# A change to a kernel

A Trainium2 kernel in Tile for eight cores. Each change is traced through the code before it is run; then its result is given, and at the end why.

## The inputs

From the reference program:

~~~python
D_MODEL = 1024
BATCH = 1
SEQ = 256
DEPTH = 2
GRID_W = 64
CTX_LEN = 256
N_EVEN = (DEPTH + 1) // 2
N_ODD = DEPTH // 2
EPS = 1e-6
A_CH = D_MODEL // 2
CONV_K = 31
B_CH = D_MODEL // 2
B_HEADS = 8
B_HD = B_CH // B_HEADS
CHUNK = 128
IN_E = 2 * A_CH + 2 * B_CH
QK_NOPE = 128
QK_ROPE = 64
V_HD = 128
MLA_HEADS = D_MODEL // V_HD
Q_RANK = 384
KV_RANK = 256
IN_O = Q_RANK + KV_RANK + QK_ROPE
ROPE_AXIS = QK_ROPE // 2
ROPE_FREQS = ROPE_AXIS // 2
ROPE_BASE = 10000.0
Q_BLOCK = 128
ATTN_SCALE = (QK_NOPE + QK_ROPE) ** -0.5
D_FF = 2816
N_EXPERTS = 8
TOP_K = 2
D_EXPERT = 3584
kernel_name = 'hybrid_conv_gmlp_mla_moe_dit'
_drawn_inputs = setup_float32
def setup_float32(seed: int = 0) -> dict:
    key = jax.random.key(0)
    ks = iter(jax.random.split(key, 64))
    def nrm(shape, s=1.0):
        return jax.random.normal(next(ks), shape, jnp.float32) * s
    def gain(shape):
        return 1.0 + nrm(shape, 0.02)
    D = D_MODEL
    return {
        'x': nrm((BATCH, SEQ, D)),
        'c': nrm((BATCH, D)),
        'ctx': nrm((BATCH, CTX_LEN, D)),
        'c_ctx': nrm((D,)),
        'w_ada': nrm((DEPTH, D, 6 * D), 0.5 * D ** -0.5),
        'b_ada': nrm((DEPTH, 6 * D), 0.02),
        'norm_g': gain((DEPTH, 2, D)),
        'e_w_in': nrm((N_EVEN, D, IN_E), D ** -0.5),
        'e_conv_w': nrm((N_EVEN, CONV_K, A_CH), CONV_K ** -0.5),
        'e_conv_b': nrm((N_EVEN, A_CH), 0.02),
        'e_ln_a_g': gain((N_EVEN, A_CH)),
        'e_ln_a_b': nrm((N_EVEN, A_CH), 0.02),
        'e_ln_v_g': gain((N_EVEN, B_CH)),
        'e_ln_v_b': nrm((N_EVEN, B_CH), 0.02),
        'e_w_s': nrm((N_EVEN, B_HEADS, CHUNK, CHUNK), CHUNK ** -0.5),
        'e_b_s': gain((N_EVEN, B_HEADS, CHUNK)),
        'e_w_out': nrm((N_EVEN, A_CH + B_CH, D), (A_CH + B_CH) ** -0.5),
        'e_ffn_w1': nrm((N_EVEN, D, D_FF), D ** -0.5),
        'e_ffn_w3': nrm((N_EVEN, D, D_FF), D ** -0.5),
        'e_ffn_w2': nrm((N_EVEN, D_FF, D), D_FF ** -0.5),
        'o_w_in': nrm((N_ODD, D, IN_O), D ** -0.5),
        'o_g_q': gain((N_ODD, Q_RANK)),
        'o_g_kv': gain((N_ODD, KV_RANK)),
        'o_w_uq': nrm((N_ODD, Q_RANK, MLA_HEADS * (QK_NOPE + QK_ROPE)), Q_RANK ** -0.5),
        'o_w_ukv': nrm((N_ODD, KV_RANK, MLA_HEADS * (QK_NOPE + V_HD)), KV_RANK ** -0.5),
        'o_w_o': nrm((N_ODD, MLA_HEADS * V_HD, D), (MLA_HEADS * V_HD) ** -0.5),
        'o_router': nrm((N_ODD, D, N_EXPERTS), D ** -0.5),
        'o_exp_w1': nrm((N_ODD, N_EXPERTS, D, D_EXPERT), D ** -0.5),
        'o_exp_w3': nrm((N_ODD, N_EXPERTS, D, D_EXPERT), D ** -0.5),
        'o_exp_w2': nrm((N_ODD, N_EXPERTS, D_EXPERT, D), D_EXPERT ** -0.5),
        'final_g': gain((D,)),
    }
def setup_float32(seed=0):
    import zlib
    import numpy as np
    out = dict(_drawn_inputs(seed))
    spreads = {}
    factors = {'ctx': 2.992,
     'norm_g': 3.029,
     'e_conv_b': 8.0,
     'e_ln_a_g': 22.596,
     'e_ln_a_b': 25.029,
     'e_ln_v_g': 8.0,
     'e_ln_v_b': 8.0,
     'e_b_s': 8.0,
     'o_g_q': 8.0,
     'o_g_kv': 8.0,
     'final_g': 19.71}
    for name, (base, spread) in spreads.items():
        noise = np.random.default_rng([zlib.crc32(name.encode()), seed]).standard_normal(out[name].shape)
        drawn = base * np.exp(spread * noise) if base else spread * noise
        out[name] = __import__('jax').numpy.asarray(drawn.astype(out[name].dtype))
    for name, factor in factors.items():
        out[name] = (out[name] * factor).astype(out[name].dtype)
    return out
def setup_inputs():
    return {k: jnp.asarray(v).astype(jnp.bfloat16) for k, v in setup_float32(0).items()}
~~~

## The kernel

This version passes the check below. Parts that the changes do not touch are left out, as marked.

~~~python
import numpy as np
import ml_dtypes
import concourse.bass as bass
from concourse import mybir
from concourse.dve_ops import TENSOR_MUL_SAT
FP = mybir.dt.float32
BF = mybir.dt.bfloat16
F16 = mybir.dt.float16
I32 = mybir.dt.int32
U32 = mybir.dt.uint32
A = mybir.AluOpType
AF = mybir.ActivationFunctionType
AX = mybir.AxisListType.X
EPS = 1e-6
ALL8 = ("core_a", "core_b", "hbm")
def input_shard_spec():
    s = {}
    s["x"] = (None, ALL8, None)
    s["ctx"] = (None, ALL8, None)
    s["c"] = (None, ALL8)
    s["c_ctx"] = (ALL8,)
    s["w_ada"] = (None, ALL8, None)
# ... lines 23 to 36 left out
def _consts():
# ... lines 38 to 53 left out
    C = np.cos(ang)
    S = np.sin(ang)
# ... lines 56 to 63 left out
    kt[:, 0:32, 64:128] = Sg.reshape(8, 32, 64)
    return bf[:, :768].astype(ml_dtypes.bfloat16), f[:, :512].copy(), kt.reshape(512, 128)
def kernel(tc, ins, outs, dbg=None):
    with tc.sbuf_pool(name="com", bufs=1) as com, tc.sbuf_pool(name="sm", bufs=1) as sm, \
            tc.sbuf_pool(name="X", bufs=1) as X:
        _body(tc, ins, outs, com, sm, X, dbg)
def _body(tc, ins, outs, com, sm, X, dbg):
# ... lines 71 to 73 left out
    V, S, T, G, Q = nc.vector, nc.scalar, nc.tensor, nc.gpsimd, nc.sync
# ... lines 75 to 77 left out
    PS = lambda shape, dt=FP: pp.tile(shape, dt, name="b", tag="b")
    eps_t = sm.tile([128, 1], FP, name="eps_t")
    V.memset(eps_t[:], EPS)
    def table(f):
        dmy = sm.tile([128, 1], FP, name="dmy", tag="dmy", bufs=1)
        S.activation(dmy[:], eps_t[:], f)
    def rsqrt_a(src, scale, n, tag, then=None, bias=True):
        q_ = sm.tile([128, n], FP, name=f"rs_y{tag}")
        y = sm.tile([128, n], FP, name=f"rs_w{tag}")
        S.activation(q_[:], src, AF.Sqrt, scale=scale, bias=eps_t[:] if bias else 0.0)
        if then is not None:
            table(then)
        V.reciprocal(y[:], q_[:])
        return y
    def warm(n):
        ps = PS([128, 512])
        for _ in range(n):
            T.matmul(ps[:], idh[:], iot[:], start=True, stop=True)
    hist = []
    gates = []
    def gate(inst):
        gates[:] = [inst]
    flight = [1300000]
    def bulk(out, in_):
        dd = Q.dma_start(out=out, in_=in_)
        if gates:
            g = gates.pop()
            tc.add_manual_dep(dd.ins, g.ins.name,
# ... lines 106 to 110 left out
        for h, hn in reversed(hist):
            left -= hn
            if left < 0:
                tc.add_manual_dep(dd.ins, h.ins.name,
# ... lines 115 to 118 left out
    XS = (0, 43008, 86016)
    XW = 129024
    rE0 = com.tile([128, 8, 32], FP, name="rE0")
    rE1 = com.tile([128, 8, 64], FP, name="rE1")
    rE1b = com.tile([128, 8, 64], FP, name="rE1b")
    rSt = com.tile([128, 8, 8], FP, name="rSt")
    HT = com.tile([128, 8, 512], F16, name="HT")
    HT2 = HT
    recA = com.tile([128, 8, 32], F16, name="recA")
    L = com.tile([128, 8, 64], F16, name="L")
    recF = com.tile([128, 4, 1024], F16, name="recF")
    recL = com.tile([128, 8, 288], F16, name="recL")
    recX = com.tile([128, 2, 128], FP, name="recX")
    RT = com.tile([128, 2, 18], FP, name="RT")
    recY = recF[:].bitcast(BF).rearrange("p b c -> p (b c)").rearrange("p (R f) -> p R f", R=8)
    H = HT[:].rearrange("p R f -> p (R f)")[:, 0:2048].rearrange("p (a c) -> p a c", a=2)
    rZ = com.tile([128, 8, 2], FP, name="rZ")
    GRP = [list(range(8))]
    xT = sm.tile([128, 512], BF, name="xT")
    cT = sm.tile([128, 2], BF, name="cT")
    wada = X.tile([128, 2, 6144], BF, name="wada", offset=XS[1])
# ... lines 140 to 144 left out
    cb = sm.tile([128, 768], BF, name="cb")
    cf = sm.tile([128, 512], FP, name="cf")
    ktab = sm.tile([128, 128], FP, name="ktab")
    prow = X.tile([128, 128], BF, name="prow", offset=XW + 13440)
    mrow = X.tile([48, 128], BF, name="mrow", offset=XW + 13952)
    ex = {}
    def load_expert(e, s, part=None):
        base = XS[s] + (e % 2) * 22528
        if e % 2 == 0:
            o13, o2 = base, base + 14336
        else:
            o13, o2 = base + 6144, base
        if e not in ex:
            ex[e] = [X.tile([128, 8, 2, 448], BF, name=f"ex13_{e}", offset=o13), None, None]
        if part not in (1, "w2", "t"):
            w13 = ex[e][0]
            for i in {"a": (0, 1), "b": (2, 3), "a0": (0,), "a1": (1,)}.get(part, (0, 1, 2, 3)):
                hf, j = divmod(i, 2)
                for n in (("o_exp_w1", "o_exp_w3")[j],):
                    bulk(w13[:, hf * 4:hf * 4 + 4, j ^ (e % 2), :],
                         ins[n][0, e, hf * 512:hf * 512 + 512, :].rearrange("(k p) c -> p k c", p=128))
        if part == "t":
            bulk(ex[e][1][:, 2], ins["o_exp_w2"][0, e, 256:384, :])
        if part in (None, 1, "w2"):
            wt = ex[("t", e // 2)] if e % 2 else X.tile([128, 1024], BF, name=f"ext{e}", offset=XS[s] + 20480)
            ex[("t", e // 2)] = wt
            w2 = X.tile([128, 3, 1024], BF, name=f"ex2_{e}", offset=o2)
            bulk(w2[:, 0:2], ins["o_exp_w2"][0, e, 0:256, :].rearrange("(j p) c -> p j c", p=128))
            if part != "w2":
                bulk(w2[:, 2], ins["o_exp_w2"][0, e, 256:384, :])
            if e % 2 == 0:
                for j in range(2):
                    bulk(wt[j * 64:j * 64 + 64, :], ins["o_exp_w2"][0, e + j, 384:448, :])
            ex[e][1:] = [w2, wt]
    owin = X.tile([128, 8, 704], BF, name="owin", offset=XW)
    wuq = X.tile([128, 3, 192], BF, name="wuq", offset=XW + 11264)
    wukv = X.tile([128, 2, 256], BF, name="wukv", offset=XW + 12416)
    grow = sm.tile([5, 128], BF, name="grow")
    iot = sm.tile([128, 512], F16, name="iot")
    apad_ = X.tile([128, 288], F16, name="apad", offset=XW + 19456)
    apad = apad_
    engines_all = {mybir.EngineType.PE, mybir.EngineType.Activation, mybir.EngineType.DVE, mybir.EngineType.Pool, mybir.EngineType.SP}
    with tc.collective(replica_groups=GRP, sems=19,
                       shared_outs=[t[:] for t in (rE0, rE1, rE1b, rSt, HT, recA, L, recF, recL, recX, RT, rZ)]) as cc, \
            tc.manual_schedule(engines=engines_all):
        sems = list(cc.sems)
        def send(dsts, srcs, pat):
            s = sems.pop(0)
            n = 0
            for d, m in zip(dsts, srcs):
                n += cc.remote_dma_broadcast_einops(d, m, remote_sem=s, **pat)
            return lambda: cc.wait_inc(s, n, acquire=list(dsts))
        AGP = dict(repeat="R p f -> S p R f")
        A2A = dict(rearrange="R p S f -> S p R f")
        AGT = dict(repeat="R (a i) c -> S (R i) a c", sizes=dict(a=2, i=16))
        Q.dma_start(out=cT[:, 0:1], in_=ins["c"][0:1, :].rearrange("o p -> p o"))
        S.dma_start(out=cT[:, 1:2], in_=ins["c_ctx"][:].rearrange("(p o) -> p o", o=1))
        Q.dma_start(out=wada[:, 0, 0:1024], in_=wa_src[:, 0, 0:1024])
        S.dma_start(out=xT[0:32, :], in_=ins["x"][0, :, 0:512])
        G.dma_start(out=prow[0:96, :], in_=ins["b_ada"].rearrange("l (v p) -> (l v) p", p=128))
        Q.dma_start(out=wada[:, 0, 1024:2048], in_=wa_src[:, 0, 1024:2048])
        S.dma_start(out=xT[64:96, :], in_=ins["x"][0, :, 512:1024])
        G.dma_start(out=prow[96:128, :], in_=ins["norm_g"].rearrange("l n (k p) -> (l n k) p", p=128))
        G.dma_start(out=mrow[0:31, 0:64], in_=ins["e_conv_w"][0])
        G.dma_start(out=mrow[31:32, 0:64], in_=ins["e_conv_b"][:, :])
        G.dma_start(out=mrow[32:40, 0:64], in_=ins["e_ln_a_g"].rearrange("o (R c) -> (o R) c", c=64))
        G.dma_start(out=mrow[40:48, 0:64], in_=ins["e_ln_a_b"].rearrange("o (R c) -> (o R) c", c=64))
# ... lines 212 to 216 left out
        idh = sm.tile([128, 128], F16, name="idh")
        identf, J64 = cf[:, 0:128], cf[:, 128:256]
        win = X.tile([128, 8, 4, 64], BF, name="win", offset=XS[1] + 24576)
        wsr = X.tile([128, 128], BF, name="wsr", offset=XW + 13696)
        lvg = sm.tile([128, 2, 64], BF, name="lvg")
        bsb = sm.tile([128, 128], BF, name="bsb")
# ... lines 223 to 226 left out
        scT = sm.tile([128, 2], F16, name="scT")
        S.activation(scT[:], cT[:], AF.Silu)
        V.memset(apad_[:], 0.0)
        def ada_tiles(ps, c0, l, vs, w):
            for v in vs:
                for k in range(8):
                    T.matmul(ps[:, c0:c0 + w], wada[:, l, (v * 8 + k) * 128:(v * 8 + k + 1) * 128], scT[:, 0:w], start=True, stop=True)
                    c0 += w
        pa = PS([128, 32])
        ada_tiles(pa, 0, 0, (0, 1), 2)
        sE0 = sm.tile([128, 32], FP, name="sE0")
        V.tensor_copy(sE0[:], pa[:])
        w_E0 = send([rE0[:]], [sE0[:]], AGP)
        V.tensor_copy(idh[:], ident)
        pt = PS([128, 1024], BF)
        T.transpose(pt[:, 0:128], prow[:], ident)
        parT = sm.tile([128, 128], FP, name="parT")
# ... lines 244 to 249 left out
        def mod_tables(tag, sh, sc, l, vs, n):
            t0 = sm.tile([128, 8, 2], FP, name=f"mt{tag}")
            Gm = sm.tile([128, 4, 2, 2], FP, name=f"mg{tag}")
            Sh = sm.tile([128, 4, 2, 2], FP, name=f"ms{tag}")
            V.tensor_tensor(t0[:], sc, bc2(bada1[:, l, vs[1], :]), op=A.add)
            V.tensor_tensor(kg(Gm[:]), gk(t0[:]), gk(bc2(ng[:, l, n, :])), op=A.mult)
            V.tensor_tensor(kg(Sh[:]), gk(sh), gk(bc2(bada[:, l, vs[0], :])), op=A.add)
            return Gm, Sh
        b1_ = sm.tile([128, 96], FP, name="bada1")
        V.tensor_scalar_add(b1_[:], parT[:, 0:96], 1.0)
        bada1 = b1_[:].rearrange("p (l v k) -> p l v k", l=2, v=6)
        def rstd_of(xin, tag, then=None):
            junk = X.tile([128, 512], BF, name=f"junk{tag}", offset=XW + 14336)
            ss = sm.tile([128, 2], FP, name=f"ss{tag}")
            n = 1 if tag == "n0" else 2
            w = 512 // n
            for h in range(n):
                S.activation(junk[:, h * w:h * w + w], xin[:, h * w:h * w + w], AF.Square, accum_out=ss[:, h:h + 1])
            if tag == "n0":
                table(AF.Sqrt)
            p1 = PS([128, 1])
            for h in range(n):
                T.matmul(p1[:], J64, ss[:, h:h + 1], start=(h == 0), stop=(h == n - 1))
            return rsqrt_a(p1[:], -2.0, 1, tag, then)
        def resid(x, tm, ps, gt, prev):
            hs = [slice(h * 256, h * 256 + 256) for h in range(2)]
            for cs in hs:
                V.tensor_tensor(tm[:, cs], ps[:, cs], gt[:, cs], op=A.mult)
            for cs in hs:
                V.tensor_tensor(x[:, cs], tm[:, cs], prev[:, cs], op=A.add)
        def norm_pre(xin, tag):
            rs = rstd_of(xin, tag)
            xn = X.tile([128, 512], F16, name=f"xn{tag}", offset=XW + 15360)
            pt = PS([128, 1024], F16)
            pt_ = PS([128, 1024], F16)
            V.tensor_scalar_mul(xn[:, 0:256], xin[:, 0:256], rs[:])
            S.activation(xn[:, 256:512], xin[:, 256:512], AF.Copy, scale=rs[:])
            for kk in range(4):
                T.transpose((pt if kk < 3 else pt_)[:, kk * 128:kk * 128 + 128], xn[:, kk * 128:kk * 128 + 128], idh[:])
            return pt, pt_
        last_pay = []
        def norm_mod(pt, tag, Gm, Sh, halves=1, after=None):
            hm = X.tile([128, 512], FP, name=f"hm{tag}", offset=XW + 16384)
            pay = X.tile([128, 512], F16, name=f"pay{tag}", offset=XW + 18432)
# ... lines 294 to 309 left out
        ada0 = sm.tile([128, 2, 8, 2], FP, name="ada0")
# ... lines 311 to 313 left out
        norm_mod(ptx, "n0", Gm0, Sh0, 2, lambda h, pay: w_HT.append(
            send([HT[:, :, h * 256:h * 256 + 256]], [pay[:, h * 256:h * 256 + 256]], AGP)))
        dbg("HT", HT)
        G.dma_start(out=lvg[:, 0, :], in_=ins["e_ln_v_g"][0:1, :].broadcast_to([128, 64]))
        G.dma_start(out=lvg[:, 1, :], in_=ins["e_ln_v_b"][0:1, :].broadcast_to([128, 64]))
        G.dma_start(out=bsb[:], in_=ins["e_b_s"][0, 0:1, :].broadcast_to([128, 128]))
# ... lines 320 to 323 left out
        mp = sm.tile([128, 48], FP, name="mp")
        V.tensor_copy(mp[:], pt[:, 0:48])
        pe1 = PS([128, 128])
        diag = X.tile([128, 31, 128], BF, name="diag", offset=XS[1] + 28672)
        mph = sm.tile([128, 32], FP, name="mph")
        V.tensor_scalar_mul(mph[:, 0:31], mp[:, 0:31], 0.5)
        def diags(k0, k1):
            for k in range(k0, k1):
                V.tensor_scalar_mul(diag[:, k, :], ident, mph[:, k:k + 1])
# ... lines 333 to 336 left out
        wout = X.tile([128, 8, 1024], BF, name="wout", offset=XS[2])
        def load_wout(hh, q):
            bulk(wout[q * 64:q * 64 + 64, hh * 4:hh * 4 + 4, :],
                 ins["e_w_out"][0, q * 512 + hh * 256:q * 512 + hh * 256 + 256, :].rearrange("(R c) n -> c R n", c=64))
        for hh, q in ((0, 0), (0, 1), (1, 0)):
            load_wout(hh, q)
        sE1 = sm.tile([128, 128], FP, name="sE1")
# ... lines 344 to 346 left out
        def chan(q):
            ps = PS([128, 256])
            for k in range(8):
                for w in range(2):
                    T.matmul(ps[w * 64:w * 64 + 64, :].rearrange("p (R l) -> p R l", R=8), win[:, k, q, :],
                             HTv[:, k % 4, k // 4, w], start=(k == 0), stop=(k == 7))
            return ps
# ... lines 354 to 362 left out
        gv = X.tile([128, 4, 64], FP, name="gv", offset=XW + 20544)
        gv2 = X.tile([128, 4, 64], FP, name="gv2", offset=XW + 21568)
        S.activation(gv[:], psv[:], AF.Gelu_apprx_tanh)
        psg = chan(1)
        th = X.tile([128, 256], FP, name="th", offset=XW + 16384)
        S.activation(th[:], psg[:], AF.Tanh, scale=0.5)
        st = sm.tile([128, 8], FP, name="st")
# ... lines 370 to 372 left out
        wsT = sm.tile([128, 128], BF, name="wsT")
        V.tensor_copy(wsT[:], pt2[:, 0:128])
        diags(13, 16)
        w_St = send([rSt[:]], [st[:]], AGP)
        psa = chan(0)
        V.scalar_tensor_tensor(apad[:, 15:271], th[:], 1.0, psa[:], op0=A.add, op1=A.mult)
        diags(16, 31)
        psu = chan(2)
        gu = X.tile([128, 256], F16, name="gu", offset=XW + 22592)
# ... lines 382 to 387 left out
        sst = sm.tile([128, 8], FP, name="sst")
        V.tensor_reduce(sst[:], rSt[:].rearrange("p R t -> p t R"), axis=AX, op=A.add)
        V.tensor_scalar_mul(sst[:], sst[:], 1.0 / 512)
        m2 = sm.tile([128, 4], FP, name="m2v")
        V.tensor_tensor(m2[:], sst[:, 0:4], sst[:, 0:4], op=A.mult)
        V.tensor_tensor(m2[:], sst[:, 4:8], m2[:], op=A.subtract)
        rvq = sm.tile([128, 4], FP, name="rvq")
# ... lines 395 to 397 left out
        vh = X.tile([128, 4, 64], F16, name="vh", offset=XW + 23616)
# ... lines 399 to 408 left out
        bo = X.tile([128, 8, 32], F16, name="bo", offset=XW + 24128)
# ... lines 410 to 412 left out
        ac = X.tile([128, 8, 32], F16, name="ac", offset=XW + 23104)
        gate(S.activation(ac[:].rearrange("p S l -> p (S l)"), psc[:], AF.Identity, bias=mp[:, 31:32]))
        load_wout(1, 1)
        wf1 = X.tile([128, 8, 352], BF, name="wf1", offset=XS[2] + 16384)
        wf3 = X.tile([128, 8, 352], BF, name="wf3", offset=XS[2] + 22016)
        wf2 = X.tile([128, 3, 1024], BF, name="wf2", offset=XS[2] + 27648)
# ... lines 419 to 422 left out
        for c0 in (0, 2048, 4096):
            bulk(wada[:, 1, c0:c0 + 2048], wa_src[:, 1, c0:c0 + 2048])
        S.copy(sE1[:, 0:64], pe1[:, 0:64])
        w_A = send([recA[:]], [ac[:]], A2A)
        w_E1a = send([rE1[:]], [sE1[:, 0:64]], AGP)
        w_bo = send([L[64:128, :, 0:32], L[64:128, :, 32:64]], [bo[0:64], bo[64:128]], A2A)
        ada1 = sm.tile([128, 128], FP, name="ada1")
        aL0 = ada1[:, 0:64].rearrange("p (v k w) -> p v k w", v=4, w=2)
        aL1 = ada1[:, 64:96].rearrange("p (v k w) -> p v k w", v=2, w=2)
        aL1x = ada1[:, 96:128].rearrange("p (v k) -> p v k", v=4)
        def row_prep(tag, cols, V=V):
            hi = sm.tile([128, 8, 2], BF, name=f"rbh{tag}")
            lo = sm.tile([128, 8, 2], BF, name=f"rbl{tag}")
            V.tensor_copy(hi[:], cols)
            V.tensor_tensor(lo[:], cols, hi[:], op=A.subtract)
            return lambda: row_exp(tag, hi, lo)
        def row_exp(tag, hi, lo):
            exps = []
            for i, h in enumerate((hi, lo)):
                ex_ = (rE1b if tag == "d" else rE1)[:].rearrange("p R t -> p (R t)").bitcast(BF)[:, i * 512:i * 512 + 512].rearrange("p (t l) -> p t l", l=32)
                nc.vector.tensor_copy(ex_, h[:].rearrange("p k w -> p (k w)").unsqueeze(2).broadcast_to([128, 16, 32]))
                exps.append(ex_)
            return exps
        def row_bcast(tag, exps):
            ps = PS([128, 512])
            for k in range(8):
                g, kk = k // 4, k % 4
                for i in range(2):
                    T.matmul(ps[g * 64:g * 64 + 64, kk * 128:kk * 128 + 128], exps[i][:, 2 * k:2 * k + 2, :], ident,
                             start=(i == 0), stop=(i == 1))
            return lambda: row_copy(tag, ps)
        def row_copy(tag, ps):
            out = sm.tile([128, 512], FP, name=f"rb{tag}", tag="rbout", bufs=3)
            S.copy(out[:], ps[:])
            return out
        def cols2(tag, src, bias, V=V):
            t = sm.tile([128, 8, 2], FP, name=f"cl{tag}")
            if len(src.shape) == 2:
                src = src.unsqueeze(2).broadcast_to([128, 8, 2])
            V.tensor_tensor(t[:], src, bias.unsqueeze(2).broadcast_to([128, 8, 2]), op=A.add)
            return t
        w_A()
        sqA = X.tile([128, 8, 32], BF, name="sqA", offset=XW + 17408)
# ... lines 466 to 472 left out
        for R in range(8):
            mm = T.matmul(psm0[:], bdiag, recA[:, R, :], start=(R == 0), stop=(R == 7))
        for R in range(8):
            T.matmul(psm1[:], bdiag, sqA[:, R, :], start=(R == 0), stop=(R == 7))
        mu = sm.tile([128, 32], F16, name="mu")
        va = sm.tile([128, 32], FP, name="va")
# ... lines 479 to 481 left out
        sa = sm.tile([128, 32], FP, name="sa")
        ra = sm.tile([128, 32], FP, name="ra")
        S.activation(sa[:], va[:], AF.Sqrt, bias=eps_t[:])
        table(AF.Silu)
        ah = X.tile([128, 8, 32], FP, name="ah", offset=XW + 20544)
# ... lines 487 to 501 left out
        for R in range(8):
# ... lines 503 to 507 left out
        x1 = sm.tile([128, 512], FP, name="x1", tag="xr", bufs=2)
        tm = X.tile([128, 512], FP, name="tm1", offset=XW + 16384)
# ... lines 510 to 513 left out
        def snd2(h, pay):
            w_H2.append(send([HT2[:, :, h * 256:h * 256 + 256]], [pay[:, h * 256:h * 256 + 256]], AGP))
        warm(3)
        ada_tiles(pe1, 64, 1, (0, 1), 2)
# ... lines 518 to 523 left out
        V.tensor_copy(sE1[:, 64:128], pe1[:, 64:128])
        w_E1b = send([rE1b[:]], [sE1[:, 64:128]], AGP)
        bulk(wuq[:], ins["o_w_uq"][0].rearrange("(k p) c -> p k c", p=128))
        bulk(wukv[:], ins["o_w_ukv"][0].rearrange("(k p) c -> p k c", p=128))
        for hh in range(2):
            bulk(owin[:, hh * 4:hh * 4 + 4], ins["o_w_in"][0, hh * 512:hh * 512 + 512].rearrange("(k p) c -> p k c", p=128))
        load_expert(0, 0)
        load_expert(1, 0, "a0")
        for dst, src in ((grow[0:3, :], ins["o_g_q"].rearrange("o (k p) -> (o k) p", p=128)),
                         (grow[3:5, :], ins["o_g_kv"].rearrange("o (k p) -> (o k) p", p=128)),
                         (ktab[64:128, :], kt_t[bass.ds(pid * 64, 64), :])):
            G.dma_start(out=dst, in_=src)
        fgb = sm.tile([128, 128], BF, name="fgb")
        rout = sm.tile([128, 8, 8], BF, name="rout")
        G.dma_start(out=fgb[:], in_=ins["final_g"].rearrange("(o c) -> o c", o=1).broadcast_to([128, 128]))
        routf = sm.tile([128, 8, 8], FP, name="routf")
        G.dma_start(out=rout[:], in_=ins["o_router"][0].rearrange("(k p) e -> p k e", p=128))
# ... lines 541 to 543 left out
        for half in range(2):
            for m in range(3):
                M = 128 if m < 2 else 96
# ... lines 547 to 557 left out
        for m in range(3):
            M = 128 if m < 2 else 96
            p1, p3 = pss_[m]
            sl = X.tile([128, 512], F16, name=f"sl{m}", offset=XW + 20544 + (m % 2) * 1024)
            S.activation(sl[0:M], p1[0:M], AF.Silu)
            gt = X.tile([128, 4, 8, 16], F16, name=f"gt{m}", offset=XS[2] + 33792 + m * 1024)
# ... lines 564 to 566 left out
        yf = X.tile([128, 4, 1024], F16, name="yf", offset=XS[2])
        s = sems.pop(0)
        n = 0
        for b in range(4):
            for hh in range(2):
                ps = PS([128, 512])
                for m in range(3):
                    M = 128 if m < 2 else 96
                    T.matmul(ps[:], gts[m][0:M, b], wf2[0:M, m, hh * 512:hh * 512 + 512], start=(m == 0), stop=(m == 2))
                mm = (V.tensor_copy if hh else S.copy)(yf[:, b, hh * 512:hh * 512 + 512], ps[:])
            n += cc.remote_dma_broadcast_einops(recF[:, b, :], yf[:, b, :], remote_sem=s, rearrange="R (S i) c -> S (R i) c")
        table(AF.Sqrt)
        gate(mm)
        wo = X.tile([128, 1024], BF, name="wo", offset=XS[2] + 22528)
        yo = X.tile([128, 2, 1024], F16, name="yo", offset=XS[2] + 24576)
        bulk(wo[:], ins["o_w_o"][0])
        load_expert(1, 0, "a1")
        load_expert(1, 0, "b")
        load_expert(1, 0, 1)
        load_expert(2, 1, "a")
        gate05 = row_bcast("b", eb)()
        V.tensor_copy(routf[:], rout[:])
# ... lines 589 to 591 left out
        gl = sm.tile([128, 5], FP, name="gl")
        V.tensor_copy(gl[:], pt[:, 0:5])
        wuqh = X.tile([128, 3, 192], F16, name="wuqh", offset=XS[2] + 38912)
        wukvh = X.tile([128, 2, 256], F16, name="wukvh", offset=XS[2] + 40064)
        wrot = X.tile([128, 3, 64], F16, name="wrot", offset=XS[2] + 41088)
# ... lines 597 to 609 left out
        x2 = sm.tile([128, 512], FP, name="x2", tag="xr", bufs=2)
        tm = X.tile([128, 512], FP, name="tm2", offset=XW + 16384)
# ... lines 612 to 617 left out
        qn = X.tile([128, 384], F16, name="qn", offset=XW + 15360)
# ... lines 619 to 621 left out
        for kk in range(4):
            for g in range(2):
                k = g * 4 + kk
                c0 = (kk * 2 + g) * 64
                T.matmul(psq[0:64, 0:384], pay[:, c0:c0 + 64], owin[:, k, 0:384], start=(kk + g == 0), stop=(kk + g == 4))
                T.matmul(psq2[64:128, 0:320], pay[:, c0:c0 + 64], owin[:, k, 384:704], start=(kk + g == 0), stop=(kk + g == 4))
        bc_c = row_bcast("c", ec)
        junk = X.tile([128, 512], BF, name="junkq", offset=XW + 14336)
        ssq = sm.tile([128, 1], FP, name="ssq")
        S.activation(junk[0:64, 0:384], psq[0:64, 0:384], AF.Square, scale=384 ** -0.5, accum_out=ssq[0:64])
        r1 = X.tile([128, 64], FP, name="r1", offset=XW + 16384)
        r2 = X.tile([128, 64], FP, name="r2", offset=XW + 16640)
        kp = psq2[64:128, 256:320]
        V.tensor_tensor(r1[64:128], kp, ktab[64:128, 0:64], op=A.mult)
        h4 = lambda ap: ap.rearrange("p (x h f) -> p x h f", x=2, h=2)
        for h in range(2):
            V.tensor_tensor(h4(r2[64:128])[:, :, h, :], h4(kp)[:, :, 1 - h, :], h4(ktab[64:128, 64:128])[:, :, h, :], op=A.mult)
        S.activation(junk[64:128, 0:256], psq2[64:128, 0:256], AF.Square, scale=256 ** -0.5, accum_out=ssq[64:128])
        V.tensor_tensor(qn[64:128, 256:320], r1[64:128], r2[64:128], op=A.add)
        rq = rsqrt_a(ssq[:], 1.0, 1, "q")
        V.tensor_scalar_mul(qn[0:64, 0:384], psq[0:64, 0:384], rq[0:64])
        S.activation(qn[64:128, 0:256], psq2[64:128, 0:256], AF.Copy, scale=rq[64:128])
        table(AF.Exp)
        pt = PS([128, 1024], F16)
        pl = X.tile([128, 288], F16, name="pl", offset=XW + 16896)
        for k in (0, 1, 2):
            T.transpose(pt[:, k * 128:k * 128 + 128], qn[:, k * 128:k * 128 + 128], idh[:])
        ptv = pt[:, 0:384].rearrange("p (k l) -> p k l", k=3)
        V.tensor_copy(pl[:, 0:96].rearrange("p (k l) -> p k l", k=3), ptv[:, :, 0:32])
        mm = V.tensor_copy(pl[:, 96:288].rearrange("p (k l) -> p k l", k=3), ptv[:, :, 64:128])
        gate(mm)
        load_expert(2, 1, "b")
        load_expert(2, 1, 1)
        load_expert(3, 1, "a0")
        w_L = send([recL[:]], [pl[:]], AGP)
        warm(7)
        gate12 = bc_c()
        ed = row_prep("d", cols2("d", aL1x[:, 1], bada[:, 1, 3])[:])()
        t14 = cols2("e", aL1x[:, 2], bada1[:, 1, 4])
        V.tensor_tensor(t14[:], t14[:], ng[:, 1, 1, :].unsqueeze(2).broadcast_to([128, 8, 2]), op=A.mult)
        ee = row_prep("e", t14[:])()
        gate15 = sm.tile([128, 8], FP, name="gate15")
        V.tensor_tensor(gate15[:], aL1x[:, 3], bada[:, 1, 5], op=A.add)
        w_L()
        dbg("recL", recL)
        rl = recL[:]
        psn = PS([128, 256])
        psr = PS([128, 256])
        r8 = lambda ap: ap.rearrange("p (R l) -> p R l", R=8)
        for k in range(3):
            T.matmul(r8(psr[0:64, :]), wuqh[:, k, 128:192], rl[:, :, k * 32:k * 32 + 32], start=(k == 0), stop=(k == 2))
            T.matmul(r8(psr[64:128, :]), wrot[:, k, :], rl[:, :, k * 32:k * 32 + 32], start=(k == 0), stop=(k == 2))
        for k in range(3):
            T.matmul(r8(psn[:]), wuqh[:, k, 0:128], rl[:, :, k * 32:k * 32 + 32], start=(k == 0), stop=(k == 2))
        psk = [PS([128, 256]), PS([128, 256])]
        for h in range(2):
            for k in range(2):
                T.matmul(psk[h][:].rearrange("p (R l) -> p R l", R=4), wukvh[:, k, 0:128],
                         rl[:, 4 * h:4 * h + 4, 96 + k * 64:160 + k * 64], start=(k == 0), stop=(k == 1))
        qT = X.tile([128, 256], F16, name="qT", offset=XW + 17536)
        S.copy(qT[:], psn[:])
        qr1 = X.tile([128, 256], FP, name="qr1", offset=XW + 18048)
        qr2 = X.tile([128, 256], FP, name="qr2", offset=XW + 19072)
        qr = X.tile([128, 256], F16, name="qr", offset=XW + 20096)
        V.tensor_tensor(qr1[0:64], psr[0:64], cf[0:64, 256:512], op=A.mult)
        V.tensor_tensor(qr2[0:64], psr[64:128], cf[64:128, 256:512], op=A.mult)
        V.tensor_tensor(qr[0:64], qr1[0:64], qr2[0:64], op=A.add)
        kT = X.tile([128, 512], F16, name="kT", offset=XW + 20608)
        V.tensor_copy(kT[:, 0:256], psk[0][:])
        S.copy(kT[:, 256:512], psk[1][:])
        psv = PS([128, 4, 128])
        for t in range(4):
            for k in range(2):
                for j in range(2):
                    T.matmul(psv[j * 64:j * 64 + 64, t, :], rl[:, 2 * t + j, 96 + k * 64:160 + k * 64], wukvh[:, k, 128:256], start=(k == 0), stop=(k == 1))
        vv = X.tile([128, 4, 128], F16, name="vv", offset=XW + 21632)
        S.copy(vv[:], psv[:])
        scale = 192.0 ** -0.5
        PT = X.tile([128, 2, 4, 128], F16, name="PT", offset=XW + 18048)
        scs = []
        for qb in range(2):
            ps = PS([128, 512])
            T.matmul(r8(ps[:]), qr[0:64, qb * 128:qb * 128 + 128], rl[0:64, :, 224:288], start=True, stop=False)
            T.matmul(ps[:], qT[:, qb * 128:qb * 128 + 128], kT[:], start=False, stop=True)
            scs.append(ps)
        Pms, rcs = [], []
        for qb in range(2):
            ps = scs[qb]
            mx = sm.tile([128, 1], FP, name=f"mx{qb}")
            V.reduce_max(mx[:], ps[:], axis=AX)
            V.tensor_scalar_mul(mx[:], mx[:], -scale)
            Pm = X.tile([128, 512], F16, name=f"Pm{qb}", offset=XW + 14336 + qb * 1024)
            sm_ = sm.tile([128, 1], FP, name=f"sx{qb}")
            S.activation(Pm[:], ps[:], AF.Exp, bias=mx[:], scale=scale, accum_out=sm_[:])
            Pms.append(Pm)
            rcs.append(sm_)
        pso = PS([128, 256])
        warm(3)
        for qb in range(2):
            Pm = Pms[qb]
            rc = sm.tile([128, 1], FP, name=f"rc{qb}")
            V.reciprocal(rc[:], rcs[qb][:])
            dg = sm.tile([128, 128], F16, name=f"dg{qb}")
            V.tensor_scalar_mul(dg[:], idh[:], rc[:])
            pt = [PS([128, 256]), PS([128, 256])]
            for t in range(4):
                T.matmul(pt[t // 2][:, t % 2 * 128:t % 2 * 128 + 128], Pm[:, t * 128:t * 128 + 128], dg[:], start=True, stop=True)
            V.tensor_copy(PT[:, qb, 0:2], pt[0][:].rearrange("p (t q) -> p t q", t=2))
            S.copy(PT[:, qb, 2:4], pt[1][:].rearrange("p (t q) -> p t q", t=2))
        for qb in range(2):
            for t in range(4):
                T.matmul(pso[:, qb * 128:qb * 128 + 128], vv[:, t, :], PT[:, qb, t, :], start=(t == 0), stop=(t == 3))
        oT = X.tile([128, 2, 8, 16], F16, name="oT", offset=XW + 17536)
        V.tensor_copy(oT[:], pso[:].rearrange("p (S b i) -> p b S i", S=8, b=2))
        so_ = sems.pop(0)
        no_ = 0
        for b in range(2):
            for hh in range(2):
                ps = PS([128, 512])
                T.matmul(ps[:], oT[:, b].rearrange("p S i -> p (S i)"), wo[:, hh * 512:hh * 512 + 512], start=True, stop=True)
                mm = (V.tensor_copy if hh else S.copy)(yo[:, b, hh * 512:hh * 512 + 512], ps[:])
            no_ += cc.remote_dma_broadcast_einops(recF[:, b, :], yo[:, b, :], remote_sem=so_, rearrange="R (S i) c -> S (R i) c")
        sh13 = row_bcast("d", ed)()
        G14 = row_bcast("e", ee)()
        table(AF.Sqrt)
        warm(4)
        gate(mm)
        load_expert(3, 1, "a1")
        load_expert(3, 1, "b")
        load_expert(3, 1, 1)
        load_expert(4, 2, "a0")
        psx = PS([128, 512])
        gz = [sm.tile([128, 4, 256], BF, name=f"gz{j}") for j in range(2)]
        for j in range(2):
            V.memset(gz[j][:, 3, :], 0.0)
        one8 = sm.tile([128, 8], FP, name="one8")
        V.memset(one8[:], 1.0)
        rt = sm.tile([32, 18], FP, name="rt")
        V.memset(rt[:], 0.0)
        cc.wait_inc(so_, no_, acquire=[recF[:, 0:2]])
        for b in range(2):
            for g in range(2):
                T.matmul(psx[g * 64:g * 64 + 64, :], sel[:, b * 64:b * 64 + 64], recF[:, b, g * 512:g * 512 + 512], start=(b == 0), stop=(b == 1))
        x3 = sm.tile([128, 512], FP, name="x3", tag="xr", bufs=2)
        tm = X.tile([128, 512], FP, name="tm3", offset=XW + 16384)
        resid(x3, tm, psx, gate12, x2)
        dbg("x3", x3)
        h2 = sm.tile([128, 512], FP, name="h2", tag="rbout", bufs=3)
        h2b = X.tile([128, 512], F16, name="h2b", offset=XW + 15360)
        G.tensor_tensor(tm[:], x3[:], G14[:], op=A.mult)
        warm(4)
        rs = rstd_of(x3[:], "n3", AF.Exp)
        warm(4)
        for hf in range(2):
            cs = slice(hf * 256, hf * 256 + 256)
            V.scalar_tensor_tensor(h2[:, cs], tm[:, cs], rs[:], sh13[:, cs], op0=A.mult, op1=A.add)
            S.copy(h2b[:, cs], h2[:, cs])
        w_H = send([H[:, :, 0:512], H[:, :, 512:1024]], [h2b[0:32], h2b[64:96]], AGT)
        ptf = [PS([128, 256]), PS([128, 256])]
        for kk in range(4):
            T.transpose(ptf[kk // 2][:, kk % 2 * 128:kk % 2 * 128 + 128], h2[:, kk * 128:kk * 128 + 128], identf)
        h2T = sm.tile([128, 512], FP, name="h2T", tag="rbout", bufs=3)
        V.tensor_copy(h2T[:, 0:256], ptf[0][:])
        S.copy(h2T[:, 256:512], ptf[1][:])
        psl = PS([32, 8])
        for i in range(8):
            T.matmul(psl[:], h2T[:, i // 2 * 128 + i % 2 * 64:i // 2 * 128 + i % 2 * 64 + 32], routf[:, i % 2 * 4 + i // 2, :], start=(i == 0), stop=(i == 7))
        lg = psl
        pp_c.__exit__(None, None, None)
        pm_c = tc.psum_pool(name="pm", bufs=1)
        pm = pm_c.__enter__()
        gdt = [pm.tile([128, 4, 256], FP, name=f"gd{j}") for j in range(2)]
        for t in gdt * 2:
            for h in range(2):
                T.matmul(t[:, 2 * h:2 * h + 2].rearrange("p b c -> p (b c)"), idh[:], iot[:], start=True, stop=True)
        t8 = sm.tile([32, 8], FP, name="t8")
        i8 = sm.tile([32, 8], U32, name="i8")
        f8 = sm.tile([32, 8], FP, name="f8")
        V.max(t8[:], lg[:])
        dm = sm.tile([32, 1], FP, name="dm")
        V.tensor_tensor(dm[:], t8[:, 1:2], t8[:, 0:1], op=A.subtract)
        S.activation(rt[:, 16:17], dm[:], AF.Exp)
        table(AF.Silu)
        V.max_index(i8[:], t8[:], lg[:])
        V.tensor_copy(f8[:], i8[:])
        for j in range(2):
            V.tensor_scalar(rt[:, j * 8:j * 8 + 8], iot[0:32, 0:8], f8[:, j:j + 1], None, op0=A.is_equal)
        w_RT = send([RT[:]], [rt[:]], AGT)
        w_H()
        w_RT()
        Mb = sm.tile([128, 2, 8], BF, name="Mb")
        gate(V.tensor_tensor(Mb[:], RT[:, :, 0:8], RT[:, :, 8:16], op=A.add))
        flight[0] = 2600000
        load_expert(4, 2, "a1")
        load_expert(4, 2, "b")
        load_expert(4, 2, 1)
        load_expert(5, 2)
        psp = pm.tile([128, 2, 256], FP, name="upC", tag="upC", bufs=1)[:].rearrange("p b c -> p (b c)")[:, 0:24].rearrange("p (a e) -> p a e", a=3)
        T.matmul(psp[:, 2, :], ones, Mb[:, 0, :], start=True, stop=False)
        T.matmul(psp[:, 2, :], ones, Mb[:, 1, :], start=False, stop=True)
        T.matmul(psp[:, 0, :], tri, Mb[:, 0, :], start=True, stop=True)
        T.matmul(psp[:, 1, :], tri, Mb[:, 1, :], start=True, stop=False)
        T.matmul(psp[:, 1, :], ones, Mb[:, 0, :], start=False, stop=True)
        wps = pm.tile([128, 2, 256], FP, name="upB", tag="upB", bufs=1)
        for _ in range(3):
            T.matmul(wps[:].rearrange("p b c -> p (b c)"), idh[:], iot[:], start=True, stop=True)
        ci = sm.tile([128, 16], I32, name="ci")
        V.tensor_scalar_max(ci[:, 0:8], psp[:, 2, :], 1.0)
        posm = sm.tile([128, 2, 8], FP, name="posm")
        V.scalar_tensor_tensor(posm[:], psp[:, 0:2, :], 1.0, Mb[:], op0=A.add, op1=A.mult)
        cnts = sm.tile([128, 3, 8], FP, name="cnts")
        S.copy(cnts[:], psp)
        x3r = X.tile([32, 1024], FP, name="x3r", offset=XW + 4096)
        S.copy(x3r[:, 0:512], x3[0:32, :])
        S.copy(x3r[:, 512:1024], x3[64:96, :])
        w_X = send([recX[:]], [x3r[:]], dict(rearrange="R (a i) (S c) -> S (R i) a c", sizes=dict(a=2, i=16, S=8)))
        s12 = sm.tile([128, 2, 2], FP, name="s12")
        so = sm.tile([128, 2, 8], FP, name="so")
        g7 = sm.tile([128, 2], FP, name="g7")
        def offsets():
            cnt = cnts[:, 2, :]
            no = sm.tile([128, 8], FP, name="no")
            V.tensor_tensor_scan(no[:], one8[:], cnt, 0.0, op0=A.mult, op1=A.add)
            V.tensor_tensor(no[:], no[:], cnt, op=A.subtract)
            V.tensor_copy(ci[:, 8:16], no[:])
            V.tensor_tensor(so[:], cnts[:, 0:2, :], no[:].unsqueeze(1).broadcast_to([128, 2, 8]), op=A.add)
        def slots():
            V.tensor_scalar_add(so[:, :, 7], so[:, :, 7], 4096.0)
            for j in range(2):
                so2 = sm.tile([128, 2, 8], FP, name=f"so2{j}")
                V.tensor_tensor(so2[:], so[:], RT[:, :, j * 8:j * 8 + 8], op=A.mult)
                V.tensor_reduce(s12[:, j, :], so2[:], axis=AX, op=A.add)
            gg2 = sm.tile([128, 2], FP, name="gg2")
            V.tensor_scalar_add(gg2[:], RT[:, :, 16], 1.0)
            V.reciprocal(gg2[:], gg2[:])
            V.tensor_tensor(RT[:, :, 17], RT[:, :, 16], gg2[:], op=A.mult)
            V.tensor_copy(RT[:, :, 16], gg2[:])
            V.tensor_tensor(g7[:], RT[:, :, 7], RT[:, :, 16], op=A.mult)
            V.tensor_tensor(gg2[:], RT[:, :, 15], RT[:, :, 17], op=A.mult)
            V.tensor_tensor(g7[:], g7[:], gg2[:], op=A.add)
        yT = X.tile([128, 8, 768], BF, name="yT", offset=XW + 8192)
        G.memset(yT[:, :, 0:512], 0.0)
        Sg = HT[:].bitcast(BF).rearrange("p R f -> p (R f)")[:, 2048:3072].rearrange("p (a c) -> p a c", a=2)
        sgt = HT[:].bitcast(BF).rearrange("p R f -> p (R f)")[:, 3072:3584]
        S7 = HT[:].bitcast(BF).rearrange("p R f -> p (R f)")[:, 3584:4096].rearrange("p (a c) -> p a c", a=2)
        gsel = sm.tile([128, 1], FP, name="gsel")
        ghi = sm.tile([128, 1], BF, name="ghi")
        glo = sm.tile([128, 1], BF, name="glo")
        gxs = rE1b[:].rearrange("p R t -> p (R t)").bitcast(BF)[:, 768:1024].rearrange("p (i c) -> p i c", i=2)
        def combine_tables():
            for a in range(2):
                G.tensor_scalar(Sg[:, a, :], iot[:], s12[:, 0, a:a + 1], RT[:, a, 16:17], op0=A.is_equal, op1=A.mult)
                G.tensor_scalar(sgt, iot[:], s12[:, 1, a:a + 1], RT[:, a, 17:18], op0=A.is_equal, op1=A.mult)
                G.tensor_tensor(Sg[:, a, :], Sg[:, a, :], sgt, op=A.add)
                G.tensor_scalar(S7[:, a, :], iot[:, 1:257], posm[:, a, 7:8], g7[:, a:a + 1], op0=A.is_equal, op1=A.mult)
            G.tensor_copy(gsel[:], gate15[:, bass.ds(pid, 1)])
            G.tensor_copy(ghi[:], gsel[:])
            G.tensor_tensor(glo[:], gsel[:], ghi[:], op=A.subtract)
            for i, gg in enumerate((ghi, glo)):
                G.tensor_copy(gxs[:, i, :], gg[:].broadcast_to([128, 128]))
        load_expert(6, 0)
        load_expert(7, 0)
        Se, xs = {}, {}
        def mk_S(e):
            Se[e] = X.tile([128, 2, 256], BF, name=f"Se{e}", offset=XW + 20480 + (e % 2) * 1024)
            for a in range(2):
                V.tensor_scalar(Se[e][:, a, :], iot[:, 1:257], posm[:, a, e:e + 1], None, op0=A.is_equal)
        mk_S(0)
        offs, nss = {}, {}
        regs = {}
        for nm, E in (("T", T), ("S", S), ("V", V)):
            regs[nm] = [E.alloc_register(f"r{nm}{i}") for i in range(8 if nm == "T" else 16)]
        def rload(nm, E, q):
            E.reg_load(regs[nm][4 * q:4 * q + 4], ci[0:1, 4 * q:4 * q + 4])
            dst, lo_, hi_ = (nss, 1, 256) if q < 2 else (offs, 0, 512)
            dst.setdefault(nm, []).extend([E.snap(regs[nm][4 * q + i], min_val=lo_, max_val=hi_) for i in range(4)])
        def shapes(nm, E, which, qs=(0, 1)):
            for i, w in which:
                for q in qs:
                    E.move_shape([E.shape_register(8 * i + 4 * q + j) for j in range(4)],
                                 [[(1, nss[nm][4 * q + j]), w, (1, 1), (1, 1)] for j in range(4)])
        rload("T", T, 0)
        shapes("T", T, ((0, (1, 1)),), (0,))
        for nm, E in (("S", S), ("V", V)):
            rload(nm, E, 0)
            shapes(nm, E, ((0, (256, 4)),), (0,))
        def d(ap, E, e, w=0):
            return ap.shape_from_register(E.shape_register(8 * w + e))
        def gather(e, j):
            if j == 0:
                xs[e] = X.tile([128, 8, 256], BF, name=f"xs{e}", offset=XW + (e % 2) * 4096)
            ps = gdt[j]
            for c in range(4):
                k = 4 * j + c
                for a in range(2):
                    T.matmul(d(ps[:, c, :], T, e), H[:, a, k * 128:k * 128 + 128], d(Se[e][:, a, :], T, e),
                             start=(a == 0), stop=(a == 1))
            o = xs[e][:, 4 * j:4 * j + 4, :]
            if j == 1:
                V.tensor_copy(d(o, V, e), d(ps[:], V, e))
            else:
                S.activation(d(o, S, e), d(ps[:], S, e), AF.Copy)
        def mulv(o, a, b):
            V.custom_op(TENSOR_MUL_SAT, out=o, in0=a, in1=b, s0=3.0e38, s1=-3.0e38)
        def up(e):
            w13 = ex[e][0][:].rearrange("p k w c -> p k (w c)")
            psA = pm.tile([128, 4, 256], FP, name="upA", tag="upA", bufs=1)
            psB = pm.tile([128, 2, 256], FP, name="upB", tag="upB", bufs=1)
            psC = pm.tile([128, 2, 256], FP, name="upC", tag="upC", bufs=1)
            at = lambda p_: (psA, p_) if p_ < 4 else (psB, p_ - 4) if p_ < 6 else (psC, 0)
            odd = e % 2
            pos = (lambda c: c - 3 if c >= 3 else c + 4) if odd else (lambda c: c)
            sl = X.tile([128, 4, 260], BF, name=f"esl{e}", offset=XW + 22528)
            gt = gz[odd]
            lo, hi = slice(0, 64), slice(64, 128)
            def mults(last):
                def one(h, m, ph, p_, sh_, q_):
                    ps, i_ = at(p_)
                    mulv(d(gt[h, m, :], V, e, 3), d(ps[ph, i_, :], V, e, 3), d(sl[sh_, q_, 0:256], V, e, 3))
                def two(h, m, ph, p_, sh_, q_):
                    ps, i_ = at(p_)
                    mulv(d(gt[h, m:m + 2], V, e, 1), d(ps[ph, i_:i_ + 2, :], V, e, 1), d(sl[sh_, q_:q_ + 2, 0:256], V, e, 2))
                if not odd and not last:
                    two(hi, 0, lo, 4, hi, 0)
                    one(lo, 0, hi, 3, lo, 0)
                    two(lo, 1, hi, 4, lo, 1)
                elif not odd:
                    one(hi, 2, lo, 6, hi, 2)
                    one(lo, 3, hi, 6, lo, 3)
                elif not last:
                    one(hi, 3, lo, 0, hi, 3)
                    two(lo, 0, lo, 4, hi, 0)
                    two(hi, 0, hi, 4, lo, 1)
                else:
                    one(lo, 2, lo, 6, hi, 2)
                    one(hi, 2, hi, 6, lo, 3)
            for p_ in range(7):
                c = p_ if not odd else (p_ + 3 if p_ < 4 else p_ - 4)
                for k in range(8):
                    T.matmul(d(at(p_)[0][:, at(p_)[1], :], T, e), w13[:, k, c * 128:c * 128 + 128], d(xs[e][:, k, :], T, e), start=(k == 0), stop=(k == 7))
                if p_ == 3:
                    S.activation(d(sl[:, :, 0:256], S, e, 1), d(psA[:], S, e), AF.Silu)
                    if e == 7:
                        combine_transposes()
                if p_ == 5:
# ... lines 967 to 970 left out
            if e == 7:
                w_X()
                upA = pm.tile([128, 4, 256], FP, name="upA", tag="upA", bufs=1)
                ex["psc"] = [upA[:, 2 * a, 0:128] for a in range(2)]
                for a in range(2):
                    T.matmul(ex["psc"][a], identf, recX[:, a, :], start=True, stop=False)
        def down(e):
            _, w2, wt = ex[e]
            if e == 7:
                y7 = X.tile([128, 8, 256], BF, name="y7", offset=XW)
                ex["y7"] = y7
                G.memset(y7[:], 0.0)
            for j in range(2):
                ps = gdt[j]
                for c in range(4):
                    c0 = (4 * j + c) * 128
                    for m in range(4):
                        lh = w2[:, m, c0:c0 + 128] if m < 3 else wt[:, c0:c0 + 128]
                        T.matmul(d(ps[:, c, :], T, e), lh, d(gz[e % 2][:, m, :], T, e), start=(m == 0), stop=(m == 3))
                if j == 0:
# ... lines 991 to 994 left out
                elif e < 7:
                    S.copy(yT[:, 4:8, bass.ds(offs["S"][e], 256)], ps[:])
                else:
                    V.tensor_copy(d(y7[:, 4:6, :], V, e, 1), d(ps[:, 0:2], V, e, 1))
# ... lines 999 to 1002 left out
        def combine_transposes():
# ... lines 1004 to 1011 left out
            for i in range(2):
                T.matmul(psg, gxs[:, i, :], ident, start=(i == 0), stop=(i == 1))
            S.copy(SgT.rearrange("p b a t -> p (b a t)"), gbf[:, 0:1024])
            S.copy(S7T.rearrange("p b a t -> p (b a t)"), gbf[:, 1024:1536])
            S.copy(gbc, psg)
        offsets()
        gather(0, 0)
# ... lines 1019 to 1031 left out
        for e in range(8):
# ... lines 1033 to 1044 left out
            if e == 6:
                s8a = sems.pop(0)
                n8a = cc.remote_dma_broadcast_einops(recY, yT[:, :, 0:512], remote_sem=s8a, **A2A)
        rec7 = recL[:].bitcast(BF)[:, :, 0:256]
        w_8b = send([rec7], [ex["y7"][:]], A2A)
        cc.wait_inc(s8a, n8a, acquire=[recF[:]])
        bank = lambda n: pm.tile([128, 2, 256], FP, name=n, tag=n, bufs=1)[:].rearrange("p b c -> p (b c)")
        upB, upC = [pm.tile([128, 2, 256], FP, name=t, tag=t, bufs=1)[:] for t in ("upB", "upC")]
# ... lines 1053 to 1055 left out
        ysb = X.tile([128, 6, 128], BF, name="ysb", offset=XW + 6144)
# ... lines 1057 to 1072 left out
        xg = X.tile([128, 2, 128], BF, name="xg", offset=XW + 5632)
        fs = sm.tile([128, 2], FP, name="fs")
        fj = X.tile([128, 128], BF, name="fj", offset=XW + 7680)
# ... lines 1076 to 1078 left out
        recZ = HT[:].bitcast(BF).rearrange("p R f -> p (R f)")[:, 0:2048].rearrange("p (R f) -> p R f", R=8)
        w_Z = send([recZ, rZ[:]], [xg[:].rearrange("p a c -> p (a c)"), fs[:]], AGP)
        w_Z()
        fsum = sm.tile([128, 2], FP, name="fsum")
        V.tensor_reduce(fsum[:], rZ[:].rearrange("p R a -> p a R"), axis=AX, op=A.add)
        rf = rsqrt_a(fsum[:], 1.0 / 1024, 2, "f")
        oz = X.tile([128, 2, 8, 128], BF, name="oz", offset=XW + 8192)
# ... lines 1086 to 1094 left out
~~~

## The check

Each version is built for the chip and then run in the instruction-level simulator with its race detector on. The run must end, and the outputs must be finite and agree with the reference within bounds. A version can fail by a data race, a semaphore race, a deadlock, NaN or inf, wrong values, a read of memory that it has not written, or a refusal by the build. The simulator fills memory that was never written with NaN and refuses most reads of bytes that still belong to an earlier tile. Tile gives a tile its slot at its first write; tiles of one tag take their slots in the order in which the code first writes them, while other ready work may be reordered; a deadlock over slots is found when the kernel is built.

## Change 1, to the kernel above

~~~diff
--- before.py
+++ after.py
@@ -748,8 +748,7 @@
         gate(mm)
         load_expert(3, 1, "a1")
         load_expert(3, 1, "b")
-        load_expert(3, 1, 1)
-        load_expert(4, 2, "a0")
+        load_expert(3, 1, "w2")
         psx = PS([128, 512])
         gz = [sm.tile([128, 4, 256], BF, name=f"gz{j}") for j in range(2)]
         for j in range(2):
@@ -812,9 +811,8 @@
         Mb = sm.tile([128, 2, 8], BF, name="Mb")
         gate(V.tensor_tensor(Mb[:], RT[:, :, 0:8], RT[:, :, 8:16], op=A.add))
         flight[0] = 2600000
-        load_expert(4, 2, "a1")
-        load_expert(4, 2, "b")
-        load_expert(4, 2, 1)
+        load_expert(3, 1, "t")
+        load_expert(4, 2)
         load_expert(5, 2)
         psp = pm.tile([128, 2, 256], FP, name="upC", tag="upC", bufs=1)[:].rearrange("p b c -> p (b c)")[:, 0:24].rearrange("p (a e) -> p a e", a=3)
         T.matmul(psp[:, 2, :], ones, Mb[:, 0, :], start=True, stop=False)
@@ -831,10 +829,10 @@
         V.scalar_tensor_tensor(posm[:], psp[:, 0:2, :], 1.0, Mb[:], op0=A.add, op1=A.mult)
         cnts = sm.tile([128, 3, 8], FP, name="cnts")
         S.copy(cnts[:], psp)
-        x3r = X.tile([32, 1024], FP, name="x3r", offset=XW + 4096)
+        x3r = recL[:].rearrange("p R f -> p (R f)").bitcast(FP)[0:32, 0:1024]
         S.copy(x3r[:, 0:512], x3[0:32, :])
         S.copy(x3r[:, 512:1024], x3[64:96, :])
-        w_X = send([recX[:]], [x3r[:]], dict(rearrange="R (a i) (S c) -> S (R i) a c", sizes=dict(a=2, i=16, S=8)))
+        w_X = send([recX[:]], [x3r], dict(rearrange="R (a i) (S c) -> S (R i) a c", sizes=dict(a=2, i=16, S=8)))
         s12 = sm.tile([128, 2, 2], FP, name="s12")
         so = sm.tile([128, 2, 8], FP, name="so")
         g7 = sm.tile([128, 2], FP, name="g7")
~~~

### Trace

1. The hunks in order.
 - Hunk 1: `load_expert(3, 1, 1)` becomes `load_expert(3, 1, "w2")`, and `load_expert(4, 2, "a0")` goes from this place.
 - Hunk 2: after `gate(V.tensor_tensor(Mb...` come `load_expert(3, 1, "t")` and a whole `load_expert(4, 2)` in place of parts a1, b, 1.
 - Hunk 3: `x3r` moves from X offset XW+4096 to an FP view of `recL`, rows 0 to 31, elements 0 to 1023; the send takes `x3r` without `[:]`.

2. Part "w2" for expert 3. `if part not in (1, "w2", "t")` skips w13. `if part in (None, 1, "w2")` runs: e is odd, so `wt = ex[("t", 1)]`, set when expert 2 ran part 1. `w2` is created and `bulk(w2[:, 0:2], ...)` issued. The third slab is skipped by `if part != "w2"`. `ex[3][1:] = [w2, wt]`.

3. Part "t" for expert 3: `bulk(ex[e][1][:, 2], ins["o_exp_w2"][0, e, 256:384, :])`. `ex[3][1]` is the w2 tile, so slab 2 gets the rows that part 1 would have loaded, before `down(3)` in code order. The None, 1, "w2" block does not run for "t". Every byte of expert 3 is written once.

4. Expert 4, whole: part None gives i in (0,1,2,3), so both halves of w1 and w3, then w2 in full and both `wt` halves. The old split a0, a1, b, 1 wrote the same set. `ex[4]` is made now at its only call. Expert 5 then finds `ex[("t", 2)]`. Base is XS[2] = 86016, o13 to 86016+14336, w2 at 100352 to 106496, wt at 106496 to 108544.

5. Does expert 4's later start meet other tiles at XS[2]? `yf`, `wo` (XS[2]+22528) and `yo` (+24576) lie there. `wo` and `yo` end use before these loads in code order, and the whole of expert 4 starts no earlier than before. Moving loads later adds no overlap with a live tile.

6. Does the gate order close a cycle? `gate(mm)` is popped by the first bulk after it, expert 3 "a1", as before. The gate on Mb is now popped by expert 3's "t" instead of expert 4's "a1". The Mb add needs RT from `w_RT()`, which needs peers' sends; none of those waits on expert 3 slab 2. The flight window depends on `hist`, partly unseen; its edges point to earlier DMAs. One Q queue keeps the issue order, and no earlier instruction reads expert 3 slab 2.

7. `recL` size: [128, 8, 288] F16 is 2304 F16 per partition, 4608 bytes, 1152 FP. `[0:32, 0:1024]` takes 4096 bytes. The bitcast on a flattened AP follows the pattern of `recY`. `x3r` is an AP [32, 1024]; `send` uses sources as given, as with `bo[0:64]`, and the einops pattern R (a i) (S c) has 32 rows and 8*128 columns. Fits.

8. `recL` is a shared receive buffer. Who writes it remotely? `w_L` (pl) before attention, and `w_8b` into `rec7 = recL...bitcast(BF)[:, :, 0:256]` after the last expert. This core's reads of `rl` (T matmuls for psr, psn, psk, psv and scores) come before the copies in program order; Tile tracks them under `manual_schedule` as local accesses, and the chain from scores through softmax to x3 also completes them.

9. Could a peer's `w_8b` land in this core's recL while this core's outgoing x3r send still reads it? A peer sends y7 after its `down(7)`. Its `up(7)` ends with `w_X()`, which waits for recX data from all cores, including this core's slice of x3r. So a peer sends y7 only after this core's data for that peer has arrived. But the send to another peer might still be reading: core A's broadcast reads row columns S*128 for each S; peer B having its slice does not show that peer C's slice was read.

10. Which bytes collide? rec7 from peer B lands in slot R=B of recL: bytes B*576 to B*576+512, all 128 partitions. x3r column slice for peer S is bytes S*512 to S*512+512. Peer B=1 writes bytes 576 to 1088, which covers slice S=1 (512 to 1024) and part of slice S=2 (1024 to 1536). Slice 2 goes to peer 2; peer 1's `w_X` wait says only that slice 1 arrived from every core.

11. Does anything else order peer 1's y7 after this core's send to peer 2? The remaining cross-core step between them is s8a: peer 1 sends yT at e == 6, but `cc.wait_inc(s8a, ...)` stands after `w_8b = send(...)`. So peer 1's y7 send waits on w_X alone, with no acknowledgement that this core's source was drained. The sender's own local wait, if any, would by itself release this core's recL only to itself; peer 1's y7 waits for nothing that this core sends after it. In the old code `x3r` was private X memory and only this core's later tiles reused it, which local tracking orders.

12. Does the send's completion give the order? The Trainium skill states nothing orders DMAs across the 16 engines. In time the gap is many experts long, but no wait covers it.

13. Ranking. Hunks 1 and 2 load the same bytes. Hunk 3 leaves an unordered remote write from peers into recL over the source of a send to other peers; a race detector working by order, not time, reports it. The forecast is a data race on recL, read by the x3r send and written by the y7 exchange.

Verdict before the run: it fails with a data race (chance of passing: 30 in 100).

### Result

The version failed with a data race.

~~~text
concourse.bass_interp.WorkerRaceCondition: Worker process crashed during simulation: 1 (exit code 1), 2 (exit code 1), 4 (exit code 1), 5 (exit code 1), 6 (exit code 1), 7 (exit code 1), 8 (exit code 1)
Worker 1 raised bass_rust.RaceCondition: Multi-core race on recL_123: prior op issued by core 0, current op issued by core 2 (detected on core 0)
WRITE(recL_123) without proper synchronization with prior op READ(recL_123) that updates DMAHOSTGEN2_88 to 96, but this WRITE only waited on DMAHOSTGEN2_88 >= 80. The prior op reads the source of core 0's remote-DMA group 22: 4 of 8 directions arrived; core 0 semaphore 116: arrival value 2, this WRITE is ordered after 0; core 1 semaphore 116: arrival value 10, this WRITE is ordered after 0; core 3 semaphore 116: arrival value 10, this WRITE is ordered after 0; core 2 semaphore 116: arrival value 10, this WRITE is ordered after 16 (semaphore values counted in increments since the start of the p [cut]
Prior Instruction I-1489 :  PL RemoteDMABroadcastHostgenTriggerAnt wait:S[Activation_88]>=78 out=[dt.float32@recX_124_set:[[256, 128], [1, 256]]] in=[dt.float32@recL_123_set:[[1152, 32], [1, 1024]]] contiguous_bytes=512 remote_sem=116 remote_sem_name=collective_15_88 local_sem_update=SyncUpdate(sync_type='semaphore', id=142, ant_name='DMAHOSTGEN2_88', update_mode='sem-add-imm', update_value=16, update_reg=None) src_stride_d=512 src_stride_i=4194304 src_stride_j=262144 dst_stride_s=4194304 dst_stride_i=512 dst_stride_j=262144 dim_i=2 dim_j=16 dst_shared=False cce=0 cce_dtype=0 replica_group_siz [cut]
[cut]
~~~

## Trying a fix

Steps 9 to 11 found this. The READ is core 0's x3r send (DMAHOSTGEN2_88 to 96, waited 80); the WRITE is core 2's y7, ordered after its own semaphore 116 at 16 only. The source needs bytes no peer rewrites: HT's upper half, outside H and recZ.

~~~diff
--- before.py
+++ after.py
@@ -830,5 +830,5 @@
         cnts = sm.tile([128, 3, 8], FP, name="cnts")
         S.copy(cnts[:], psp)
-        x3r = recL[:].rearrange("p R f -> p (R f)").bitcast(FP)[0:32, 0:1024]
+        x3r = HT[:].rearrange("p R f -> p (R f)").bitcast(FP)[0:32, 1024:2048]
         S.copy(x3r[:, 0:512], x3[0:32, :])
         S.copy(x3r[:, 512:1024], x3[64:96, :])
~~~

HT holds 8192 bytes per partition; the view takes 4096 to 8191, while H and recZ take 0 to 4095. Sg, sgt and S7 reuse the upper half only through local writes, which wait for the send's local completion. HT2's earlier arrivals are consumed first. No space is added. The risk is a left-out use of HT, or a fault in the delayed loads that the race hid. Chance of passing: 85 in 100.

The patched version passed the check.

The run confirms that the build and the detector accept the patched version, which was not run on a chip. The patch cures the fault and keeps hunks 1 and 2 and a source outside X. It gives up one freedom: `Sg`, `sgt` and `S7` now wait for the send's reads. XW + 4096, used before the change, was another home. "bytes no peer rewrites" holds only from here on: peers pushed HT's upper half earlier. "HT2's earlier arrivals are consumed first" guesses at left-out lines.

## Why change 1 failed

The rule is that a remote push must be ordered after every read of the bytes it overwrites; of one push's deliveries, a receiver's arrival count for that push covers only those to that receiver, since each of the eight senders adds 2 to every receiver's semaphore. Before the change `x3r` lay in X, where no peer writes, so local order was enough.

On a chip nothing printed shows harm, several experts of work lie between the send and the push, and only the checker objects.

The trace in hindsight. Steps 10 and 11 decided it. Step 11's ground, that `cc.wait_inc(s8a` stands after `w_8b`, is not the reason: that call only declares a count, for which later accesses of `recF` wait, and the y7 push touches no `recF`, so it would not hold the y7 push from an earlier place either.

Step 5: that `wo` (XS[2]+22528) and `yo` (+24576) "lie there" is false for expert 4, which ends at 108544 = XS[2] + 22528, where `wo` begins.

Step 7: "The bitcast on a flattened AP follows the pattern of `recY`" is false; `recY` is bitcast first, to a type of the same size, and flattened after. `ex_` and `gxs` are views that flatten first and then change the element size.

Step 9: "`w_X()`, which waits" is false; it only declares the count, and the matmul reading `recX` waits.

Step 10: "covers slice S=1 (512 to 1024)" is false; the write starts at 576, so it covers 448 of the 512 bytes, plus 64 bytes of slice 2.

Step 6 left `hist` partly unseen; the patched version keeps hunks 1 and 2 and passes, which closes that doubt for the simulator.

To carry over. When the source of a push to several cores is moved into a buffer that peers later write, check that each peer's write is ordered after the deliveries to all of those cores or after the push's local completion, not only after its own.
